# Hybrid attention step: split-precision projections, two attention branches, gated output projections

A Trainium2 kernel in Tile, and a series of changes to it. Each change is traced through the code, then its result is given.

The kernel normalizes 1,024 prompt rows and 64 sample rows, transposes them on the tensor engine and keeps them in SBUF as a high and a low float32r part. Its first phase runs six weight blocks of 256 columns, with nine row tiles in each; step (i, ti) is row tile number ti of block i. Products accumulate in PSUM, the scalar, vector and GPSIMD engines normalize and split them again, and DMAs issued from `SP` carry most operands to DRAM tiles for the later attention and output phases. Side work is placed at fixed steps: cache keys and `rel_bias` pass through the single slot of tag `ck`, and most cb values come from a scheme of seven block products. Dependency semaphores order the engines, and each tag's slots pass from tile to tile once the reads and writes of the earlier tile have finished.

## The inputs

The reference program's inputs, by name, type and shape:

~~~text
x_prompt: float32 [1, 1024, 1024]
x_sample: float32 [1, 64, 1024]
cache_sb_k: float32 [1, 1, 512, 8, 64]
cache_sb_v: float32 [1, 1, 512, 8, 64]
cache_cb_k: float32 [1, 1, 512, 8, 64]
cache_cb_v: float32 [1, 1, 512, 8, 64]
norm_w: float32 [1, 1024]
w_in: float32 [1, 1024, 6144]
q_norm_w: float32 [1, 64]
k_norm_w: float32 [1, 64]
rel_bias: float32 [1, 8, 257]
w_proj_sb: float32 [1, 512, 1024]
w_proj_cb: float32 [1, 512, 1024]
w_out: float32 [1, 1024, 1024]
~~~

## The kernel

This version passes the check below. Parts that the changes do not touch are left out, as marked.

~~~python
from contextlib import ExitStack
import concourse.bass as bass
import concourse.tile as tile
from concourse import mybir
from concourse._compat import with_exitstack
from concourse.masks import make_identity
F32 = mybir.dt.float32
F32R = mybir.dt.float32r
AF = mybir.ActivationFunctionType
OP = mybir.AluOpType
AX = mybir.AxisListType
PS = bass.MemoryType.PSUM
DR = bass.MemoryType.DRAM
D = 1024
KT = 8
NP = 1024
NS = 64
T = NP + NS
NT = 9
PAST = 512
NPAIR = 4
EPS = 1e-6
BIG = 1e30
CH = [(0, 384), (384, 768), (768, 1088)]
HF = T // 2
XC = [(0, 256), (256, HF)]
XO = 576
@with_exitstack
def hybrid_step_kernel(ctx: ExitStack, tc: tile.TileContext, x_prompt, x_sample, c_sbk, c_sbv, c_cbk, c_cbv,
# ... lines 30 to 32 left out
    V, A, G, TE, SP = nc.vector, nc.scalar, nc.gpsimd, nc.tensor, nc.sync
# ... lines 34 to 42 left out
    def rdma(out, in_):
        out, in_ = (a if isinstance(a, bass.AP) else a[:] for a in (out, in_))
        SP.dma_start(out.bitcast(F32), in_.bitcast(F32))
    def rows(t):
        return 128 if t < 8 else NS
    def tok(prompt, sample, t):
        return prompt[t * 128:(t + 1) * 128] if t < 8 else sample[:, :]
    def xc(t):
        return t * 128 if t < 4 else XO + (t - 4) * 128
    def pieces(a, b):
        out = []
        for c0, c1, n0 in ((0, 512, 0), (512, XO, NP), (XO, T, 512)):
            x, y = max(a, c0), min(b, c1)
            if x < y:
                out.append((x - a, n0 + x - c0, y - x))
        return out
    dram = ctx.enter_context(tc.tile_pool(name="dram", bufs=1, space=DR))
    d_sbv = dram.tile([T, 512], F32, name="d_sbv")
    d_dv = dram.tile([T + PAST, 512], F32, name="d_dv")
    d_cbv = dram.tile([T, 512], F32, name="d_cbv")
    d_qT = {b: [dram.tile([128, 2, T], F32R, name=f"d_q{b}T{p}") for p in range(NPAIR)] for b in ("sb", "cb")}
    d_kT = {b: [dram.tile([128, 2, T], F32R, name=f"d_k{b}T{p}") for p in range(NPAIR)] for b in ("sb", "cb")}
    d_cT = {b: [dram.tile([128, 2, PAST], F32R, name=f"d_c{b}T{p}") for p in range(NPAIR)] for b in ("sb", "cb")}
    d_z = {b: [dram.tile([128, T], F32, name=f"d_z{b}{p}") for p in range(NPAIR)] for b in ("sb", "cb")}
    d_g = {b: [dram.tile([128, T], F32, name=f"d_g{b}{u}") for u in range(KT)] for b in ("sb", "cb")}
    d_o = {b: [[dram.tile([128, w], F32, name=f"d_o{b}{p}{h}") for h, w in enumerate((768, T - 768))]
               for p in range(NPAIR)] for b in ("sb", "cb")}
    d_rb = [dram.tile([128, 768], F32, name=f"d_rb{h}") for h in range(8)]
    consts = ctx.enter_context(tc.tile_pool(name="consts", bufs=1))
    def pad(pool, n):
        pool.tile([128, n // 4], F32, name=f"pad{n}", bufs=1)
    pad(consts, 96)
    ident = consts.tile([128, 128], F32, name="ident")
    make_identity(nc, ident)
    pad(consts, 64)
    wpool = ctx.enter_context(tc.tile_pool(name="wp", bufs=2))
    turn = [0]
    def shifted(pool, shape, odd):
        o = 0 if turn[0] % 2 == odd else 32
        turn[0] += 1
        t = pool.tile([128, 1056], F32R, name="wlox", bufs=2)[:, o:o + 1024]
        if len(shape) == 4:
            return t.rearrange("p (s k n) -> p s k n", s=shape[1], k=shape[2])
        return t.rearrange("p (k n) -> p k n", k=shape[1])
    class Weights:
        def __init__(self):
            self.src, self.raw, self.sp = {}, {}, {}
        def load(self, key, pool, src, shape, extra="", nx=1):
            raw = pool.tile(shape, F32, name="wraw" + extra, bufs=nx if extra else 2)
            SP.dma_start(raw, src)
            self.raw[key] = (raw, pool, shape, extra)
        def hi(self, key, cuts=1):
            raw, pool, shape, extra = self.raw[key]
            h = pool.tile(shape, F32R, name="whi" + extra, bufs=2)
# ... lines 97 to 100 left out
        def lo(self, key, eng=None):
            raw, pool, shape, extra = self.raw.pop(key)
            h = self.sp[key][0]
            l = shifted(pool, shape, 0) if extra else pool.tile(shape, F32R, name="wlo", bufs=2)
            (eng or G).tensor_tensor(out=l, in0=raw, in1=h[:].bitcast(F32), op=OP.subtract)
            self.sp[key] = (h, l)
        def split(self, key, eng=None):
            self.hi(key)
            self.lo(key, eng)
    W = Weights()
    def load_unit(j):
        c = units[j][1]
        W.load(("u", j), wpool, w_in[:, c:c + 128].rearrange("(k p) n -> p k n", p=128), [128, KT, 128])
    xpool = ctx.enter_context(tc.tile_pool(name="xn", bufs=1, side="right"))
    x0 = xpool.tile([128, 4, T], F32R, name="xa")
    xm = xpool.tile([128, 2, 4, T], F32R, name="xm")
    x3 = xpool.tile([128, 4, T], F32R, name="xb")
    pad(xpool, 128)
    xhl = [[x0[:], xm[:, 0]], [xm[:, 1], x3[:]]]
    def xk(s, k):
        return xhl[s][k // 4][:, k % 4]
# ... lines 122 to 129 left out
    def put_t(dst, src):
        A.activation(dst[0], src, AF.Copy)
        V.tensor_tensor(out=dst[1], in0=src, in1=dst[0].bitcast(F32), op=OP.subtract)
    def make_t(tm, pool):
        x = lambda s, h, k, c: xhl[s][h][:, k, c * HF:(c + 1) * HF].bitcast(F32)
        t = lambda n, s, k: tm[n][s][:, k, :HF]
        held, raw = [], {}
        def put():
            while held:
                n, k, src = held.pop()
                put_t([t(n, s, k) for s in range(2)], src)
        def total(n, k, first, *rest):
            d = pool.tile([128, HF], F32, name="d")
# ... lines 143 to 148 left out
        def job(n, k):
            m, p = OP.subtract, OP.add
            if n in (0, 2):
                a, b = ((0, 1), (0, 0)) if n == 0 else ((1, 1), (0, 1))
# ... lines 153 to 164 left out
    psF = ctx.enter_context(tc.tile_pool(name="af", bufs=2, space=PS))
    with ExitStack() as ph:
        sx = ExitStack()
        natx = sx.enter_context(tc.tile_pool(name="natx", bufs=2))
        pn = ph.enter_context(tc.tile_pool(name="pn", bufs=2))
        tq = ph.enter_context(tc.tile_pool(name="tq", bufs=2))
        p1x = ExitStack()
        p1h = p1x.enter_context(tc.tile_pool(name="p1h", bufs=3))
        p1 = p1x.enter_context(tc.tile_pool(name="p1", bufs=2))
        p0x = ExitStack()
        p0 = p0x.enter_context(tc.tile_pool(name="p0", bufs=2))
        pad(pn, 64)
        xs = pn.tile([128, KT, 128], F32R, name="xs", bufs=1)
        pst = ExitStack()
        psA = pst.enter_context(tc.tile_pool(name="p1acc", bufs=1, space=PS))
        psT = pst.enter_context(tc.tile_pool(name="p1tr", bufs=2, space=PS))
        psK = pst.enter_context(tc.tile_pool(name="p1k", bufs=1, space=PS))
        TO = [8] + list(range(8))
        NB = [1024, 2560, 2816, 2048, 2304, 1280]
        NV = 3072
        nb = len(NB)
        xts, xns, hl, cks = {}, {}, {}, {}
        def load_x(t):
            xt = p0.tile([128, D], F32, name="xt", bufs=4)
            SP.dma_start(xt[:rows(t)], tok(x_prompt, x_sample, t))
            xts[t] = xt
        def load_nat(i, h):
            W.load((i, h), wpool if h == 0 else natx,
                   w_in[h * 512:(h + 1) * 512, NB[i]:NB[i] + 256].rearrange("(k p) n -> p k n", p=128),
                   [128, 4, 256], "" if h == 0 else "x")
        load_x(8)
        nw8 = pn.tile([8, 128], F32, name="nw8", bufs=1)
# ... lines 197 to 202 left out
        half = pn.tile([128, 8], F32, name="half", bufs=1)
        G.memset(half, -0.5)
        wqk = pn.tile([128, 2, 64], F32, name="wqk", bufs=1)
        rbs = {}
        def load_rb():
            rbs[0] = p1.tile([128, 8, 257], F32, name="ck", bufs=1)
            SP.dma_start(rbs[0], rel_bias[0:1].to_broadcast([128, 8, 257]))
        def make_rb(h):
            rb = rbs[0]
            rx = p1h.tile([128, 768], F32, name="rx", bufs=2)
            V.tensor_scalar(rx[:, 0:512], rb[:, h, 256:257].to_broadcast([128, 512]), -1.0, None, op0=OP.mult)
            V.tensor_scalar(rx[:, 512:768], rb[:, h, 255::-1], -1.0, None, op0=OP.mult)
            SP.dma_start(d_rb[h], rx)
        def rsqrt(dst, src, scale, n):
            G.tensor_scalar(dst, src, scale, EPS, op0=OP.mult, op1=OP.add)
            G.tensor_tensor(out=dst, in0=dst, in1=half[:src.shape[0], :n], op=OP.pow)
        rst = {}
        def prep_s(t):
            r = rows(t)
            sq = p0.tile([128, D], F32, name="sq", bufs=1)
            ms = p0.tile([128, 1], F32, name="ms", bufs=4)
            rst[t] = p0.tile([128, 1], F32, name="rs", bufs=4)
            A.activation(sq[:r], xts[t][:r], AF.Square, accum_out=ms[:r])
            rsqrt(rst[t][:r], ms[:r], 1.0 / D, 1)
        def prep_a(t, halves=(0, 1)):
            r = rows(t)
            if t not in xns:
                xns[t] = p0.tile([128, D], F32, name="xn", bufs=2)
            for hf in halves:
                c = slice(512 * hf, 512 * hf + 512)
                V.scalar_tensor_tensor(xns[t][:r, c], xts[t][:r, c], rst[t][:r], nw[:r, c], op0=OP.mult, op1=OP.mult)
            if halves[-1] == 1:
                del xts[t]
        def prep_b(t, between=None):
            r = rows(t)
            xn = xns.pop(t)
            for hf in range(2):
                pt = psT.tile([128, 4, 128], F32, name="pt")
                for k in range(4):
                    TE.transpose(pt[:, k, :r], xn[:r, (hf * 4 + k) * 128:(hf * 4 + k + 1) * 128], ident[:r, :r])
                if t == 8:
# ... lines 244 to 247 left out
                    V.tensor_tensor(out=s[:, :, 64:128], in0=pt[:, :, :r], in1=s[:, :, 0:64].bitcast(F32),
                                    op=OP.subtract)
                    continue
                h, l = (xhl[s][hf][:, :, xc(t):xc(t) + r] for s in range(2))
                A.activation(h, pt[:, :, :r], AF.Copy)
                V.tensor_tensor(out=l, in0=pt[:, :, :r], in1=h.bitcast(F32), op=OP.subtract)
        def fold(pool, ps):
            n = ps.shape[-1]
            lo = pool.tile([64, 256], F32, name="fl", bufs=1)
            A.activation(lo[:, :n], ps[64:128], AF.Copy)
            V.tensor_tensor(out=lo[:, :n], in0=ps[0:64], in1=lo[:, :n], op=OP.add)
            return lo
        def evac_nat(i, t, ps):
# ... lines 261 to 266 left out
            if grp == 2:
                v = ps if t == 8 else pn.tile([128, 256], F32, name="vst", bufs=3)
# ... lines 269 to 273 left out
            sq = p1.tile([128, 256], F32, name="sqn")
            ms = p1.tile([128, 4], F32, name="msn")
            rs = p1.tile([128, 4], F32, name="rsn", bufs=3)
            qn = p1.tile([128, 4, 64], F32, name="qn", bufs=5)
            A.activation(sq[:r], ps[:r, :], AF.Square)
            V.tensor_tensor(out=qn[:r], in0=ps[:r].rearrange("p (h d) -> p h d", d=64),
                            in1=wqk[:r, None, 1 if grp == 5 else 0, :].to_broadcast([r, 4, 64]), op=OP.mult)
            V.tensor_reduce(ms[:r], sq[:r].rearrange("p (h d) -> p h d", d=64), axis=AX.X, op=OP.add)
            rsqrt(rs[:r], ms[:r], 1.0 / 64, 4)
            return qn, rs
        def norm_nat(i, t, qn, rs):
            r = rows(t)
            n0 = NB[i] % 512
            isk = 1 if NB[i] // 512 == 5 else 0
            for h in range(4):
                A.activation(qn[:r, h], qn[:r, h], AF.Copy, scale=rs[:r, h:h + 1])
            if isk:
                if t == 8:
                    SP.dma_start(o_cbk_s[:, n0:n0 + 256], qn[:r].rearrange("p h d -> p (h d)"))
                elif t >= 4:
                    SP.dma_start(o_cbk_p[(t - 4) * 128:(t - 3) * 128, n0:n0 + 256],
                                 qn[:r].rearrange("p h d -> p (h d)"))
        def post_nat(i, t, qn):
            r = rows(t)
            c0 = NB[i]
            isk = 1 if c0 // 512 == 5 else 0
            p0 = (c0 % 512) // 128
            if t in (8, 4):
                hl[0] = p1h.tile([128, 2, 2, 576], F32R, name="hl", bufs=3)
            h = hl[0]
            pt = psK.tile([128, 2, 128], F32, name="pk")
            for j in range(2):
                TE.transpose(pt[:, j, :r], qn[:r].rearrange("p h d -> p (h d)")[:, j * 128:(j + 1) * 128],
                             ident[:r, :r])
            c = 512 if t == 8 else (t % 4) * 128
            o = slice(c, c + r)
            A.activation(h[:, :, 0, o], pt[:, :, :r], AF.Copy)
            V.tensor_tensor(out=h[:, :, 1, o], in0=pt[:, :, :r], in1=h[:, :, 0, o].bitcast(F32), op=OP.subtract)
            dst = (d_kT if isk else d_qT)["cb"]
            if t in (3, 7):
                for j in range(2):
# ... lines 315 to 317 left out
        def cache_load(b):
            src = c_sbk if b == "sb" else c_cbk
            ck = p1.tile([128, 4, 512], F32, name="ck", bufs=1)
            SP.dma_start(ck, src.rearrange("(t p) c -> p t c", p=128))
            cks[b] = ck
        def cache_pair(b, p):
            pt = psK.tile([128, 4, 128], F32, name="pc")
            for t in range(4):
                TE.transpose(pt[:, t], cks[b][:, t, p * 128:(p + 1) * 128], ident)
            h = p1.tile([128, 2, 512], F32R, name="hc", bufs=1)
            A.activation(h[:, 0], pt[:].rearrange("p t c -> p (t c)"), AF.Copy)
            V.tensor_tensor(out=h[:, 1], in0=pt[:].rearrange("p t c -> p (t c)"), in1=h[:, 0].bitcast(F32),
                            op=OP.subtract)
            rdma(d_cT[b][p], h)
        raws, blk, sums = {}, {}, {}
        def load_raw(n):
# ... lines 334 to 340 left out
            raws[n] = (natx if own else wpool).tile([128, 4, 256], F32, name="wrawx" if own else "wraw",
                                                    bufs=1 if own else 2)
            SP.dma_start(raws[n], w_in[h * 512:(h + 1) * 512, c:c + 256].rearrange("(k p) n -> p k n", p=128))
        def presum(n):
# ... lines 345 to 349 left out
            def total(x, y, op):
                d = ws.tile([128, 4, 128], F32, name="ws")
                V.tensor_tensor(out=d, in0=x, in1=y, op=op)
                return d[:]
            if s == 1:
                sums[1] = total(r1[:, :, b], r2[:, :, b], OP.add)
                sums[2] = total(sums[1], r1[:, :, a], OP.subtract)
            elif s == 4:
                sums[3] = total(r1[:, :, a], r1[:, :, b], OP.subtract)
                load_raw(2 * i + 3)
            else:
                sums[4] = total(r2[:, :, a], sums[2], OP.subtract)
        def prep(n):
            i, s = divmod(n, 7)
# ... lines 364 to 378 left out
            elif s in (2, 4):
                t = natx.tile(shape, F32R, name="whix", bufs=2)
            else:
                t = wpool.tile(shape, F32R, name="whi" if s == 5 else "wlo", bufs=2)
            A.activation(t[:, 0], src, AF.Copy)
            G.tensor_tensor(out=t[:, 1], in0=src, in1=t[:, 0].bitcast(F32), op=OP.subtract)
            blk[n] = t
            if s == 6:
                load_raw(2 * i + 4)
        quad, comb, made = {}, [], {}
        def load_quad(h, w, pool, name, bufs):
            quad[h, w] = pool.tile([128, 4, 256], F32, name=name, bufs=bufs)
            SP.dma_start(quad[h, w], w_in[h * 512:(h + 1) * 512, NV + 256 * w:NV + 256 * w + 256]
                         .rearrange("(k p) n -> p k n", p=128))
        def split_quad(src, eng=None):
            n = len(comb)
            pool, x = ((wpool, ""), (natx, "x"))[n % 2]
            h = pool.tile([128, 4, 256], F32R, name="whi" + x, bufs=2)
            A.activation(h, src, AF.Copy)
            l = shifted(pool, [128, 4, 256], 0) if x else pool.tile([128, 4, 256], F32R, name="wlo", bufs=2)
            (eng or G).tensor_tensor(out=l, in0=src, in1=h[:].bitcast(F32), op=OP.subtract)
            comb.append((h, l))
        load_x(3)
        idle = psK.tile([128, 4, 128], F32, name="pc")
        def beat(n):
            for k in range(n):
                TE.matmul(idle[:, k % 4], ident, ident, start=True, stop=True)
        beat(4)
        nwt = pn.tile([128, 8], F32, name="nwt", bufs=1)
        spread = [psF.tile([128, 512], F32, name="acc") for c in range(2)]
# ... lines 409 to 411 left out
        nw = p0.tile([128, D], F32, name="nw", bufs=1)
        for c in range(2):
            for k in range(4):
                TE.transpose(spread[c][:, k * 128:(k + 1) * 128],
                             nwt[:, 4 * c + k:4 * c + k + 1].to_broadcast([128, 128]), ident)
            V.tensor_copy(nw[:, c * 512:(c + 1) * 512], spread[c])
        beat(5)
# ... lines 419 to 442 left out
        def product(ps, t, ns, k, n, first, last):
            w = W.sp[i, k // 4][n // (ns - 1)][:, k % 4]
            x = xs[:, k] if t == 8 else xk(n % 2, k)[:, xc(t):xc(t) + rows(t)]
            TE.matmul(ps, x, w, start=first, stop=last)
        tms = [None] * 4
        jobs_at = [(2, 0), (2, 3), (2, 6), (3, 0), (3, 4), (3, 7), (4, 1), (4, 4)]
        def open_t(ns):
            tp = sx.enter_context(tc.tile_pool(name=f"tp{ns[0]}", bufs=1, side="right"))
            for n in ns:
                tms[n] = [tp.tile([128, 4, XO], F32R, name=f"t{n}{s}") for s in "hl"]
            if ns[0] == 0:
                pad(tp, 128)
        for i in range(nb):
# ... lines 456 to 459 left out
            for ti, t in enumerate(TO):
                r = rows(t)
                last = (i, ti) >= (nb - 1, NT - 3)
                ps = (psA if ti % 3 == 2 and not last else psF).tile([128, 512], F32, name="acc")[:, :256]
                ns = 2 if t == 8 else 3
                steps = [(k, n) for k in range(KT) for n in range(ns)]
                if i == 0:
                    steps.sort(key=lambda e: (e[1], e[0]))
                    if ti == 0:
                        part8, steps = steps[12:], steps[:12]
                for m, (k, n) in enumerate(steps):
                    if i == 0 and m == (4, 20, 18, 14, 10, 6, 2, 0, -1)[ti]:
                        ready(ti)
                    if i == 0 and ti == 1 and m == 8:
                        for m8, e in enumerate(part8):
                            product(ps8, 8, 2, *e, False, m8 == 3)
                    product(ps, t, ns, k, n, m == 0, ti + i > 0 and m == len(steps) - 1)
                if i == 0 and ti == 0:
                    ps8 = ps
                    continue
                if i == 0 and ti == 1:
                    evac_nat(0, 8, ps8)
                if len(pend) >= 3 or (pend and pend[0][0] < i and (ti > 3 or i == nb - 1)):
                    post_nat(*pend.pop(0))
                got = evac_nat(i, t, ps)
# ... lines 485 to 488 left out
                if i == 0:
                    if ti == 2:
                        load_nat(1, 0)
                        load_nat(1, 1)
                        SP.dma_start(wqk[:, 0], q_norm_w[0:1, :].to_broadcast([128, 64]))
                        SP.dma_start(wqk[:, 1], k_norm_w[0:1, :].to_broadcast([128, 64]))
                if ti in (3, 6) and i > 0 or ti in (6, 7) and i == 0:
                    h = 1 if ti == (6 if i else 7) else 0
                    if i + 1 < nb:
                        W.split((i + 1, h), V if i == 0 and h else None)
                    if i + 2 < nb:
                        load_nat(i + 2, h)
                    elif i + 2 == nb:
                        load_quad(h, 0, *((natx, "wrawx", 1) if h else (wpool, "wraw", 2)))
                if (i, ti) == (0, 4):
                    load_rb()
                if (9 * i + ti - 9) % 2 == 0 and 0 <= 9 * i + ti - 9 < 16:
                    make_rb((9 * i + ti - 9) // 2)
                if i == nb - 1 and ti == 1:
                    load_quad(0, 1, wpool, "wraw", 2)
                    load_quad(1, 1, pn, "q11", 1)
# ... lines 510 to 512 left out
                if i == nb - 1 and ti == 3:
# ... lines 514 to 517 left out
                    nu = ph.enter_context(tc.tile_pool(name="nu", bufs=2))
                    wsx = ExitStack()
                    wn = wsx.enter_context(tc.tile_pool(name="wn", bufs=1))
                    split_quad(quad[0, 0])
                if (i, ti) == (nb - 1, 6):
                    made[1], made[2] = (wn.tile([128, 4, 256], F32, name=f"s{n}") for n in (1, 2))
                    V.tensor_tensor(out=made[1], in0=quad[0, 1], in1=quad[1, 1], op=OP.add)
                    V.tensor_tensor(out=made[2], in0=made[1], in1=quad[0, 0], op=OP.subtract)
                    split_quad(made[2], V)
                    V.tensor_tensor(out=quad[0, 0], in0=quad[0, 0], in1=quad[0, 1], op=OP.subtract)
                if (i, ti) in jobs_at or i == nb - 1 and ti >= 4:
                    next(tjobs)
                if (i, ti) in ((2, 6), (3, 7)):
                    cache_load("sb" if i == 2 else "cb")
                if i in (3, 4) and ti in (1, 3, 5, 7):
                    cache_pair("sb" if i == 3 else "cb", ti // 2)
                if (i, ti) in ((1, 1), (1, 5)):
                    for s in range(2):
                        h = ti // 4
                        for c in range(2):
                            o = 512 + c * 32
                            G.tensor_copy(xhl[s][h][:, :, o:o + 32],
                                          xs[:, 4 * h:4 * h + 4, 64 * s + 32 * c:64 * s + 32 * c + 32])
                if (i, ti) == (1, 0):
                    V.tensor_scalar(wqk[:, 0], wqk[:, 0], -0.125, None, op0=OP.mult)
        pst.close()
        psB = sx.enter_context(tc.tile_pool(name="a2p", bufs=1, space=PS))
        def put_v(w, half, c, src):
            n = slice(256 * w, 256 * w + 256)
            for tt, v in enumerate(src):
                a = half * 480 + 32 + c * 256 + 128 * tt
                r = min(128, 512 - a) if half == 0 else 128
                SP.dma_start(d_cbv[a:a + r, n], v[:r])
                if half:
                    SP.dma_start(o_cbv_p[a - 512:a - 384, n], v)
                elif r < 128:
                    SP.dma_start(d_cbv[NP:NP + 32, n], v[96:128])
                    SP.dma_start(o_cbv_s[0:32, n], v[96:128])
        def sample(w, h, ws_):
            if h == 0:
                made["a", w] = psF.tile([128, 512], F32, name="acc")[:, :256]
# ... lines 559 to 571 left out
        SUM = {1: 1, 2: 0, 4: 2, 5: 3}
        USE = (0, 1, 2, 3, 5, 6, 7)
        bank, s1, u2 = {}, {}, {}
        for s in range(7):
            if s == 0:
                split_quad(made[1])
                split_quad(quad[1, 0])
                sample(0, 0, comb[0])
            elif s == 1:
                split_quad(quad[0, 1])
            elif s == 2:
                split_quad(quad[0, 0], V)
            elif s == 3:
                V.tensor_tensor(out=made[2], in0=quad[1, 0], in1=made[2], op=OP.subtract)
                split_quad(quad[1, 1])
                load_raw(0)
                load_raw(1)
                sample(0, 1, comb[3])
            elif s == 4:
                split_quad(made[2])
                sample(1, 0, comb[4])
            elif s == 5:
                sample(1, 1, comb[6])
                wsx.close()
                ws = sx.enter_context(tc.tile_pool(name="ws", bufs=3, side="right"))
# ... lines 597 to 602 left out
            for c in range(2):
                if s < 3:
                    bank["1231223"[s], c] = psB.tile([128, 512], F32, name=f"b{'1231223'[s]}{c}")
# ... lines 606 to 613 left out
                if s == 0:
                    s1[c] = nu.tile([128, 512], F32, name="s1")
                    A.activation(s1[c], ps, AF.Copy)
                elif s == 1:
                    u2[c] = nu.tile([128, 512], F32, name="u2")
                    V.tensor_tensor(out=u2[c], in0=ps, in1=s1[c], op=OP.add)
                elif s == 3:
                    v = nu.tile([128, 512], F32, name="o")
                    A.activation(v, ps, AF.Copy)
                    put_v(0, 0, c, two(v))
                elif s == 4:
                    v = nu.tile([128, 512], F32, name="o")
# ... lines 626 to 634 left out
                if 2 * s + c < 3:
                    next(tjobs)
        assert not list(tjobs)
    with ExitStack() as ph:
        up = ph.enter_context(tc.tile_pool(name="a2u", bufs=3))
        LEAD, HB = 5, 4
        later = []
        def soon(n, f):
            later.append([n, f])
        def step():
            for e in later[:]:
                e[0] -= 1
                if e[0] < 0:
                    later.remove(e)
                    e[1]()
        def stores(pair, half, c, src, dst):
            a, b = XC[c]
            for o, n0, n in pieces(half * HF + a, half * HF + b):
                pair(dst[..., n0:n0 + n], src[..., o:o + n])
        def emit(i, w, half, c, src, ps):
# ... lines 655 to 657 left out
            if kind in ("sig", "silu", "copy"):
                sg = up.tile([128, 2, 288], F32R, name="hl", bufs=HB)[:, 0].bitcast(F32)
                A.activation(sg[:, :n], src[:, :n], AF.Copy if kind == "copy" else AF.Sigmoid)
                if kind == "silu":
                    V.tensor_tensor(out=sg[:, :n], in0=sg[:, :n], in1=src[:, :n], op=OP.mult)
                soon(0, lambda: stores(plain, half, c, sg[:, :n], arg[w][:]))
                return
            h = up.tile([128, 2, 288], F32R, name="hl", bufs=HB)
            A.activation(h[:, 0, :n], src[:, :n], AF.Copy)
            V.tensor_tensor(out=h[:, 1, :n], in0=src[:, :n], in1=h[:, 0, :n].bitcast(F32), op=OP.subtract)
            p = arg + w
            dst = (d_kT if kind == "k" else d_qT)["sb"][p]
# ... lines 670 to 673 left out
            if ps:
                kf = up.tile([128, 288], F32, name="kf", bufs=2)
                V.tensor_copy(kf[:, :n], src[:, :n])
            def out():
                pt = psF.tile([128, 512], F32, name="acc")
                ko = up.tile([128, 256], F32, name="ko", bufs=4)
# ... lines 680 to 687 left out
                if len(cuts) > 2:
                    kos = up.tile([32, 128], F32, name="kos", bufs=4)
# ... lines 690 to 703 left out
        def dv_load(r0, rows_, cur, prev, c):
            a, b = (up.tile([128, n], F32, name=x, bufs=m)[:, :256] for x, n, m in (("ko", 256, 4), ("kf", 288, 2)))
# ... lines 706 to 715 left out
        def dv_sub():
            r0, r, c, a, b = dvs.pop(0)
            G.tensor_tensor(out=a[:r], in0=a[:r], in1=b[:r], op=OP.subtract)
            soon(0, lambda: SP.dma_start(d_dv[r0:r0 + r, c], a[:r]))
        dv_jobs = []
# ... lines 721 to 726 left out
        def dv_step(load):
            if load and dv_jobs:
                dv_load(*dv_jobs.pop(0))
            elif not load and (len(dvs) > 1 or dvs and not dv_jobs):
                dv_sub()
# ... lines 732 to 739 left out
        BANK = "1231223"
        for i in range(len(pairs)):
            bank, s1, u2, u3 = {}, {}, {}, {}
            for s in range(7):
# ... lines 744 to 754 left out
                for c, (a, b) in enumerate(XC):
                    m = b - a
                    if s < 3:
                        bank[BANK[s], c] = psB.tile([128, 512], F32, name=f"b{BANK[s]}{c}")
# ... lines 759 to 763 left out
                    if s == 0:
                        s1[c] = up.tile([128, 288], F32, name="s1")
                        A.activation(s1[c][:, :m], ps[:, :m], AF.Copy)
                    elif s in (1, 4):
                        u = up.tile([128, 288], F32, name="u2" if s == 1 else "u3")
# ... lines 769 to 787 left out
    ak = att.enter_context(tc.tile_pool(name="ak", bufs=2))
    pad(ak, 64)
    am = att.enter_context(tc.tile_pool(name="am", bufs=2))
    pad(am, 64)
    psZ = att.enter_context(tc.tile_pool(name="az", bufs=3, space=PS))
    psT = att.enter_context(tc.tile_pool(name="at", bufs=2, space=PS))
    psO = att.enter_context(tc.tile_pool(name="ao", bufs=1, space=PS))
    ab = att.enter_context(tc.tile_pool(name="ab", bufs=1))
    sbx = ExitStack()
    ax = sbx.enter_context(tc.tile_pool(name="axs", bufs=2))
    imp = ax.tile([128, NP], F32, name="imp", bufs=1)
    G.memset(imp[:, 0:896], 0.0)
    V.tensor_tensor_scan(imp[:, 896:1024], ident, ident, 0.0, op0=OP.max, op1=OP.max)
    ims = ax.tile([128, 576], F32, name="ims", bufs=1)
# ... lines 802 to 804 left out
    vl = ax.tile([128, NPAIR, 16], F32, name="vl", bufs=1)
    vrow = ax.tile([16, 512], F32, name="vrow", bufs=1)
    def load_vl():
        SP.dma_start(vrow[0:8], d_sbv[0:NP].rearrange("(t q) c -> t q c", q=128)[:, 127])
        SP.dma_start(vrow[8:9], d_sbv[T - 1:T])
    def make_vl():
        pt = psT.tile([128, 4, 128], F32, name="pt")
        for p in range(NPAIR):
            TE.transpose(pt[:, p, 0:9], vrow[0:9, p * 128:(p + 1) * 128], ident[0:9, 0:9])
        V.tensor_copy(vl[:, :, 0:9], pt[:, :, 0:9])
# ... lines 815 to 823 left out
    def store_later(dst, src, n=0):
        deferred.append((0, lambda: G.dma_start(dst, src)))
    def place_k(dst, src, o0, o1, a, b):
        for hd in range(2):
            for m in range(2):
                rdma(dst[m * 64:m * 64 + 64, hd, a:b], src[hd * 64:hd * 64 + 64, m, o0:o1])
# ... lines 830 to 838 left out
    sqs = am.tile([128, 2, 128], F32R, name="sqs", bufs=1)
    G.memset(sqs[:].bitcast(F32), 0.0)
    def alloc_q(key, ci):
        if ci == 3:
            SQ[key, 3] = sqs
        else:
            n = min(CH[ci][1], NP) - CH[ci][0]
            SQ[key, ci] = am.tile([128, 4, n], F32R, name=f"sq{ci}", bufs=2 if ci == 2 else 1)
        return SQ[key, ci]
    def alloc_k(key, s):
        if s:
            KS[key, 1] = ak.tile([128, 2, 576], F32R, name="kss", bufs=1)
        else:
            KS[key, 0] = ak.tile([128, 2, NP], F32R, name="ks", bufs=2)
        return KS[key, s]
    def load_v(b, p):
        src, cache, n0 = (d_dv, d_dv[NP:NP + PAST], NP + PAST) if b == "sb" else (d_cbv, c_cbv, NP)
        c = slice(p * 128, (p + 1) * 128)
        vp = am.tile([128, 8, 128], F32, name="vp", bufs=2)
        vs = am.tile([128, 5, 128], F32, name="vs", bufs=1)
# ... lines 859 to 862 left out
    def load_q(b, p, ci):
        x, y = CH[ci] if ci < 3 else (NP, T)
        if ci < 3:
            y = min(y, NP)
        place_q(alloc_q((b, p), ci), d_qT[b][p][:], x, y)
    def load_k(b, p, s):
        if s:
            ks = alloc_k((b, p), 1)
            rdma(ks[:, :, 0:512], d_cT[b][p])
            rdma(ks[:, :, 512:576], d_kT[b][p][:, :, NP:T])
        else:
            place_k(alloc_k((b, p), 0), d_kT[b][p][:], 0, NP, 0, NP)
    def ev_act(func, dst, ci, a, b, ps):
        n = b - a
        sg = am.tile([128, 384], F32, name="sg", bufs=3)
        A.activation(sg[:, :n], ps[:, :n], func)
        for o, n0, m in pieces(a, b):
            store_later(dst[:, n0:n0 + m], sg[:, o:o + m])
    KIND = {"ev_act": ev_act}
# ... lines 882 to 897 left out
    def run_fill():
        for j, (kind, c, args) in enumerate(units):
            wh, wl = W.sp.pop(("u", j))
            for ci, (a, b) in enumerate(CH):
                ps = psF.tile([128, 512], F32, name="acc")
                for k in range(KT):
                    for n, (w, x) in enumerate(((wh, 0), (wh, 1), (wl, 0))):
                        TE.matmul(ps[:, :b - a], w[:, k], xk(x, k)[:, a:b], start=k == 0 and n == 0,
                                  stop=k == KT - 1 and n == 2)
                        if ci == k == n == 0 and j + 1 == len(units):
                            load_og("sb", 0, late["y"])
                            late["tbx"] = ExitStack()
                            late["tbp"] = late["tbx"].enter_context(tc.tile_pool(name="tbp", bufs=1, side="right"))
# ... lines 911 to 926 left out
        late["tbt"] = xpool.tile([128, KT, T], F32, name="xm")
# ... lines 928 to 931 left out
    def og(b, s, p):
        return xhl[s][s][:, p] if b == "sb" else late["og"][s][:, p]
    def tb(u):
        return late["tbt"][:, u]
    def load_proj(i):
        if i < 8:
# ... lines 938 to 942 left out
            raw = wpool.tile([128, 4, 256], F32, name="wraw")
# ... lines 944 to 948 left out
    def load_og(b, ci, stage, ps=range(NPAIR)):
        a, e = CH[ci]
        for p in ps:
            if b == "sb":
                ots[ci, p] = stage.tile([128, 384], F32, name="ot", bufs=4)
            elif p % 2 == 0:
                t = stage.tile([128, 2, 384], F32, name="ot", bufs=2)
# ... lines 956 to 958 left out
    def og_hi(b, ci, p):
        a, e = CH[ci]
        A.activation(og(b, 0, p)[:, a:e], ots[ci, p][:, :e - a], AF.Copy)
    def og_lo(b, ci, p):
        a, e = CH[ci]
        ot = ots.pop((ci, p))
        (V if p % 2 and (b, ci) not in (("cb", 0), ("cb", 1)) else G).tensor_tensor(out=og(b, 1, p)[:, a:e], in0=ot[:, :e - a],
                                          in1=og(b, 0, p)[:, a:e].bitcast(F32), op=OP.subtract)
    def make_og(b, ci):
        for p in range(NPAIR):
            og_hi(b, ci, p)
            og_lo(b, ci, p)
    gts = {}
    def load_gate(pool, name, key, us, ci):
        a, e = CH[ci]
        gts[key] = pool.tile([128, 2, 384], F32, name=name, bufs=2)
        for w, d in enumerate(us):
            SP.dma_start(gts[key][:, w, :e - a], d[:, a:e])
    def proj_sb(pool):
# ... lines 978 to 981 left out
        for j, (i, ci) in enumerate(order):
# ... lines 983 to 989 left out
            for uu in range(2):
                cw = slice(uu * 128, uu * 128 + 128)
                ps = psF.tile([128, 512], F32, name="acc")
# ... lines 993 to 1005 left out
    def load_gcb(j):
        if j < 12:
            i, ci = divmod(j, 3)
            load_gate(*((late["tbp"], "gt") if j % 4 < 2 else (late["y"], "ot")), ("cb", j),
                      (d_g["cb"][i], d_g["cb"][i + 4]), ci)
    def sig(j):
        if j < 12:
            a, e = CH[j % 3]
            t = gts["cb", j][:, :, :e - a]
            A.activation(t, t, AF.Sigmoid)
    def proj_cb(j):
# ... lines 1017 to 1028 left out
        if ci:
            ps = late["psB"].tile([128, 2, 512], F32, name=f"b{ci + 1}")
            pp = [ps[:, uu] for uu in range(2)]
        else:
            pp = [late["psA"].tile([128, 512], F32, name=f"b1{uu}") for uu in range(2)]
# ... lines 1034 to 1045 left out
    def kept(u, a, e):
        hh, hl = late["h"][u // 4]
        return hh[:, u % 4, a:e], hl[:, u % 4, a:e], tb(u)[:, a:e]
    def keep_hi(j):
        i, ci = divmod(j, 3)
        a, e = CH[ci]
        for u, z in ((i, 512), (i + 4, NP)):
            if a < min(e, z):
                hh, _, f = kept(u, a, min(e, z))
                A.activation(hh, f, AF.Copy)
    def keep_lo(j):
        i, ci = divmod(j, 3)
        a, e = CH[ci]
        for u, z in ((i, 512), (i + 4, NP)):
            if a < min(e, z):
                hh, hl, f = kept(u, a, min(e, z))
                G.tensor_tensor(out=hl, in0=f, in1=hh.bitcast(F32), op=OP.subtract)
    def sums_h(k):
        f, tk = late["tbt"], late["tk"][k]
        x = lambda h, c: f[:, k + 4 * h, 512 * c:512 * c + 512]
        d = [psF.tile([128, 512], F32, name="acc")[:] for _ in range(2)]
        def high(n):
            for j in range(2):
                A.activation(tk[:, 0, n + j], d[j], AF.Copy)
        def low(n):
            for j in range(2):
                V.tensor_tensor(out=tk[:, 1, n + j], in0=d[j], in1=tk[:, 0, n + j].bitcast(F32), op=OP.subtract)
# ... lines 1073 to 1107 left out
    def qk(i):
# ... lines 1109 to 1113 left out
        be = am.tile([128, NP], F32, name="be", bufs=5)
# ... lines 1115 to 1118 left out
        if b == "cb":
            kp = am.tile([128, 4], F32, name="sm", bufs=6)
            bt = BI[2 * p + hd] if t < 8 else BI["s", p]
            off = 0 if t == 8 else 640 - n
        for j, (x, y) in enumerate(hs):
            z = psZ.tile([128, 512], F32, name="z")
# ... lines 1125 to 1136 left out
    def soft(i):
        n = band(*seq[i][::2])[1]
        be, kp = st[i]
        j = 1 if n > 512 else 0
        A.activation(be[:, :n], be[:, :n], AF.Exp, bias=kp[:, j:j + 1], scale=-1.0, accum_out=kp[:, 2:3])
# ... lines 1142 to 1152 left out
    def wbase(b, j):
        return max(0, 2 * j - 4) if b == "cb" and j < 4 else 0
    flip = [0]
    def tr(i):
# ... lines 1157 to 1167 left out
        for g, kbs in groups.items():
            wk = (b, p, j, hd, g)
            if wk not in wT:
                wT[wk] = ak.tile([128, 4, 256], F32, name="wT", bufs=6)
            w = wT[wk]
            pt = psT.tile([128, 4, 128], F32, name="pt")
# ... lines 1174 to 1188 left out
    def load_z(b, p, j):
        zt = ak.tile([128, 256], F32, name="zt", bufs=4)
        nq = 256 if j < 4 else 64
        SP.dma_start(zt[:, :nq], d_z[b][p][:, 256 * j:256 * j + nq])
        zts[b, p, j] = zt
    def av(b, p, j):
        o = psO.tile([128, 256], F32, name="o")
# ... lines 1196 to 1247 left out
    def load_bias(h):
        bt = ab.tile([128, 640], F32, name="bias", bufs=4)
# ... lines 1250 to 1254 left out
        if h % 2:
            bs = BI["s", h // 2] = ab.tile([128, 576], F32, name="bsm", bufs=1)
# ... lines 1257 to 1268 left out
    FP = 180
# ... lines 1270 to 1279 left out
    LAG = 4
    avq = []
    for i in range(len(seq) + LAG + 2):
        m = 0
        if i < len(seq):
            b, p, t, hd = seq[i]
            if b == "cb" and p == 0 and t == 8 and hd == 0:
                sbx.close()
                yst = ExitStack()
                late["y"] = yst.enter_context(tc.tile_pool(name="ay", bufs=2))
# ... lines 1290 to 1325 left out
    hp = ctx.enter_context(tc.tile_pool(name="hp", bufs=1))
    wslot = lambda n, dt=F32: hp.tile([128, 4, 256], dt, name=f"wo{n}")
# ... lines 1328 to 1330 left out
    tk = late["tk"] = [hp.tile([128, 2, 4, 512], F32R, name=f"tk{k}") for k in range(3)]
    late["h"] = {0: [hp.tile([128, 4, 512], F32R, name=f"h0{s}") for s in "hl"]}
    m4 = ExitStack()
    gp = m4.enter_context(tc.tile_pool(name="ogc", bufs=1))
    late["og"] = [gp.tile([128, NPAIR, T], F32R, name=f"og{s}") for s in range(2)]
    late["y"] = m4.enter_context(tc.tile_pool(name="p4", bufs=2))
    oraw, oblk, osum = {}, {}, {}
    def w_quarter(i, r, w):
        c = 512 * i + 256 * w
        return w_out[512 * r:512 * r + 512, c:c + 256].rearrange("(k p) n -> p k n", p=128)
    def load_ow(n, pool, name, bufs=None):
        oraw[n] = pool.tile([128, 4, 256], F32, name=name, bufs=bufs)
        SP.dma_start(oraw[n], w_quarter(*n))
    _lp = load_proj
    def load_proj(i):
        if i < 8:
            _lp(i)
        else:
            load_ow((0, i - 8, 0), wpool, "wraw", 2)
    OP_ = [0, 3, 2, 1, 4, "b", 5, 6]
    def prep_o(n, eng=G):
# ... lines 1352 to 1356 left out
        def total(name, x, y, op):
            d = (late["ev"][1][:, 8:12] if name is None
                 else late["ow2"].tile([128, 4, 256], F32, name=name, bufs=1)[:])
            V.tensor_tensor(out=d, in0=x, in1=y, op=op)
            return d
# ... lines 1362 to 1371 left out
        if q % 4 < 2:
            h, l = (wpool.tile([128, 4, 256], F32R, name=x, bufs=2) for x in ("whi", "wlo"))
# ... lines 1374 to 1379 left out
    for ci in range(3):
# ... lines 1381 to 1383 left out
        if ci == 2:
# ... lines 1385 to 1387 left out
            late["h"][1] = [xpool.tile([128, 4, T], F32R, name=f"x{s}") for s in "ab"]
# ... lines 1389 to 1394 left out
    psA = late["psA"] = ctx.enter_context(tc.tile_pool(name="o5", bufs=1, space=PS))
    late["psB"] = m4.enter_context(tc.tile_pool(name="p5", bufs=1, space=PS))
# ... lines 1397 to 1420 left out
    psB = ctx.enter_context(tc.tile_pool(name="o6", bufs=1, space=PS))
    ow1 = late["ow"] = ctx.enter_context(tc.tile_pool(name="ow1", bufs=2))
    s1 = [ow1.tile([128, 2, 256], F32, name="s1", bufs=2) for _ in range(2)]
    hs = ow1.tile([128, KT, 128], F32R, name="hs", bufs=1)
    load_ow((0, 0, 1), ow1, "qraw", 2)
    load_ow((0, 1, 1), ow1, "qraw", 2)
    ow = late["ow2"] = ctx.enter_context(tc.tile_pool(name="ow2", bufs=2))
    slots = [ow.tile([128, 2, 256], F32, name="xr", bufs=2) for _ in range(2)]
    osum[1] = wsum[2][:]
    tk.append(ow1.tile([128, 2, 4, 512], F32R, name="tk3", bufs=1))
    def parts_hs():
        f = late["tbt"][:, :, NP:T]
        A.activation(hs[:, :, 0:64], f, AF.Copy)
        G.tensor_tensor(out=hs[:, :, 64:128], in0=f, in1=hs[:, :, 0:64].bitcast(F32), op=OP.subtract)
    def last_sums():
# ... lines 1436 to 1445 left out
        late["ev"] = xpool.tile([128, 34, 256], F32, name="xm")
        late["ev"] = [late["ev"][:, 17 * j:17 * j + 17] for j in range(2)]
    xrs = {}
    def load_r(i, w, half, c=0, eng=A):
        cs = slice(512 * i + 256 * w, 512 * i + 256 * w + 256)
        if half is None:
            xrs[i, w, None, 0] = ow.tile([64, 256], F32, name="xs", bufs=1)
# ... lines 1453 to 1458 left out
    def store_y(i, w, half, c, y):
        cs = slice(512 * i + 256 * w, 512 * i + 256 * w + 256)
        a = 512 * half + 256 * c
        A.dma_start(y_p[a:a + 256, cs].rearrange("(t q) n -> q t n", q=128), y)
# ... lines 1463 to 1466 left out
    OB = {0: 1, 1: 2, 2: 3, 3: 1, 4: 2, 5: 2, 6: 3}
# ... lines 1468 to 1470 left out
    def parts():
        ev, ev2 = late["ev"]
        return ([ev[:, 2 * c:2 * c + 2] for c in range(2)], [ev[:, 4 + 2 * c:6 + 2 * c] for c in range(2)],
                [e[:, 12 + 2 * j:14 + 2 * j] for j in range(2) for e in (ev, ev2)])
    for i in range(2):
# ... lines 1476 to 1478 left out
        for q, s in enumerate(OP_):
# ... lines 1480 to 1493 left out
            for c in range(2) if s != "b" else ():
                if s < 3:
                    bank[OB[s], c] = (psB if s else psA).tile([128, 2, 256], F32, name=f"b{OB[s]}{c}")
# ... lines 1497 to 1535 left out
            for s_, wh, wl in ([] if n == 0 else [(0,) + first, (3, wh, wl)] if n == 1 else
# ... lines 1537 to 1539 left out
                if r == 0:
                    sam[w] = (psB.tile([128, 2, 256], F32, name="b20")[:, 0] if n < 2
                              else psF.tile([128, 512], F32, name="acc")[:, :256])
# ... lines 1543 to 1546 left out
                if r == 1:
                    cs = slice(512 * i + 256 * w, 512 * i + 256 * w + 256)
                    lo = ow.tile([64, 256], F32, name="fl", bufs=1)
# ... lines 1550 to 1565 left out
_INS = ['x_prompt', 'x_sample', 'cache_sb_k', 'cache_sb_v', 'cache_cb_k', 'cache_cb_v', 'norm_w', 'w_in',
        'q_norm_w', 'k_norm_w', 'rel_bias', 'w_proj_sb', 'w_proj_cb', 'w_out']
_OUTS = [(1, 1024, 1024), (1, 64, 1024),
         (1, 1, 1024, 8, 64), (1, 1, 1024, 8, 64), (1, 1, 512, 8, 64), (1, 1, 512, 8, 64),
         (1, 1, 64, 8, 64), (1, 1, 64, 8, 64), (1, 1, 64, 8, 64), (1, 1, 64, 8, 64)]
def kernel(**inputs):
# ... lines 1572 to 1577 left out
    for name in _INS:
        a = _np.ascontiguousarray(inputs[name])
        arrays[f"in_{name}_dram"] = a
        args.append(nc.dram_tensor(f"in_{name}_dram", a.shape, mybir.dt.from_np(a.dtype),
                                   kind="ExternalInput").ap())
    for i, shape in enumerate(_OUTS):
        args.append(nc.dram_tensor(f"out_{i}_dram", shape, F32, kind="ExternalOutput").ap())
# ... lines 1585 to 1589 left out
~~~

## The check

Each version is built for the chip and then run in the instruction-level simulator with its race detector on. The run must end, and the outputs must be finite and agree with the reference within bounds. A version can fail by a data race (a PSUM bank conflict among them), a semaphore race, a deadlock, NaN or inf, wrong values, a read of memory that it has not written, or a refusal by the build. The simulator fills memory that was never written with NaN and refuses most reads of bytes that still belong to an earlier tile. Tile gives a tile its slot at its first write; tiles of one tag take their slots in the order in which the code first writes them, while other ready work may be reordered; a deadlock over slots is found when the kernel is built.

## Change 1, to the kernel above

~~~diff
--- before.py
+++ after.py
@@ -209,7 +209,7 @@
             SP.dma_start(rbs[0], rel_bias[0:1].to_broadcast([128, 8, 257]))
         def make_rb(h):
             rb = rbs[0]
-            rx = p1h.tile([128, 768], F32, name="rx", bufs=2)
+            rx = p1h.tile([128, 768], F32, name="rx", bufs=3)
             V.tensor_scalar(rx[:, 0:512], rb[:, h, 256:257].to_broadcast([128, 512]), -1.0, None, op0=OP.mult)
             V.tensor_scalar(rx[:, 512:768], rb[:, h, 255::-1], -1.0, None, op0=OP.mult)
             SP.dma_start(d_rb[h], rx)
@@ -500,10 +500,10 @@
                         load_nat(i + 2, h)
                     elif i + 2 == nb:
                         load_quad(h, 0, *((natx, "wrawx", 1) if h else (wpool, "wraw", 2)))
-                if (i, ti) == (0, 4):
+                if (i, ti) == (4, 2):
                     load_rb()
-                if (9 * i + ti - 9) % 2 == 0 and 0 <= 9 * i + ti - 9 < 16:
-                    make_rb((9 * i + ti - 9) // 2)
+                if 0 <= 9 * i + ti - 40 < 8:
+                    make_rb(9 * i + ti - 40)
                 if i == nb - 1 and ti == 1:
                     load_quad(0, 1, wpool, "wraw", 2)
                     load_quad(1, 1, pn, "q11", 1)
~~~

The change gives `rx` a third buffer, moves `load_rb()` to (4, 2) and runs `make_rb` in eight consecutive steps from (4, 4). Two things are to be checked: whether the single `ck` slot can pass from `cks["cb"]` to `rbs[0]` with every `cache_pair("cb", p)` read served and no circular wait, and whether all eight `make_rb` calls come before `p1` and `p1h` close.

`cks["cb"]` is loaded at (3, 7) and read by `cache_pair("cb", p)` at (4, 1), (4, 3), (4, 5) and (4, 7). `load_rb()` at (4, 2) asks for the same tag, `ck` with `bufs=1`, so its DMA waits for pairs 1 to 3. At (4, 4) `make_rb(0)` puts a read of `rbs[0]` on the Vector queue, which the Trainium skill, page "PSUM — Partial Sum Buffer", calls strict FIFO.

At (4, 5) the transposes of `post_nat` take the one `pk` slot, but the `V.tensor_tensor` that reads it stands behind `make_rb(0)`. At (4, 6) the next `post_nat` waits for that slot. `tc.manual_schedule()` keeps each engine's instructions in the order written, so the transposes of `cache_pair("cb", 3)` at (4, 7), the last readers of `cks["cb"]`, stand behind it. The circle closes: `ck`, `make_rb(0)`, `pk`, pair 3, `ck`.

The eight `make_rb` calls run from (4, 4) to (5, 2), before the last block's `ti == 3` branch. Their placement against the pools is not what stops the build.

Verdict: it deadlocks.

Result: the version deadlocked.

~~~text
DeadlockException: Deadlock detected!
Tile ck_2149 (needed by I-2150, InstDMACopy from kernel.py::209) is waiting for a slot of tag 'ck' (without tag= or offset=, a tile's tag is its name) of pool 'p1' (bufs=1); all of that tag's slots are held by ck_1951.
Tile pk_2347 (needed by I-2348, InstMatmult from kernel.py::306) is waiting for a slot of tag 'pk' (without tag= or offset=, a tile's tag is its name) of pool 'p1k' (bufs=1); all of that tag's slots are held by pk_2291.
If the tiles on a line above must be live at the same time, raise bufs= for their tag or give some of them another tag.
  line 1585, in kernel: with _tile.TileContext(nc) as tc:
~~~

## Change 2, to the kernel above

This one passes the check and is taken as given; a later change starts from it.

~~~diff
--- before.py
+++ after.py
@@ -209,7 +209,7 @@
             SP.dma_start(rbs[0], rel_bias[0:1].to_broadcast([128, 8, 257]))
         def make_rb(h):
             rb = rbs[0]
-            rx = p1h.tile([128, 768], F32, name="rx", bufs=2)
+            rx = p1h.tile([128, 768], F32, name="rx", bufs=3)
             V.tensor_scalar(rx[:, 0:512], rb[:, h, 256:257].to_broadcast([128, 512]), -1.0, None, op0=OP.mult)
             V.tensor_scalar(rx[:, 512:768], rb[:, h, 255::-1], -1.0, None, op0=OP.mult)
             SP.dma_start(d_rb[h], rx)
~~~

## Change 3, to the kernel above

~~~diff
--- before.py
+++ after.py
@@ -285,8 +285,9 @@
             r = rows(t)
             n0 = NB[i] % 512
             isk = 1 if NB[i] // 512 == 5 else 0
-            for h in range(4):
-                A.activation(qn[:r, h], qn[:r, h], AF.Copy, scale=rs[:r, h:h + 1])
+            V.tensor_tensor(out=qn[:r], in0=qn[:r], in1=rs[:r, :, None].to_broadcast([r, 4, 64]), op=OP.mult)
+            V.tensor_tensor(out=qn[:r], in0=qn[:r], in1=wqk[:r, None, isk, :].to_broadcast([r, 4, 64]),
+                            op=OP.mult)
             if isk:
                 if t == 8:
                     SP.dma_start(o_cbk_s[:, n0:n0 + 256], qn[:r].rearrange("p h d -> p (h d)"))
@@ -299,7 +300,7 @@
             isk = 1 if c0 // 512 == 5 else 0
             p0 = (c0 % 512) // 128
             if t in (8, 4):
-                hl[0] = p1h.tile([128, 2, 2, 576], F32R, name="hl", bufs=3)
+                hl[0] = p1.tile([128, 2, 2, 576], F32R, name="hl", bufs=3)
             h = hl[0]
             pt = psK.tile([128, 2, 128], F32, name="pk")
             for j in range(2):
~~~

The change replaces the four `A.activation` scalings in `norm_nat` with two `V.tensor_tensor` multiplies, by `rs` and by `wqk`, and allocates `hl` from `p1` instead of `p1h`. Two things are to be checked: whether `evac_nat` and `norm_nat` together apply `rs` and `wqk` to `qn` exactly once each, and whether `hl` in `p1` fits and stays allocated until the last `post_nat` store.

`evac_nat` writes `qn` as `ps` times `wqk[:r, None, 1 if grp == 5 else 0, :]`, so the norm weight is already in `qn` when `norm_nat` starts. The four activations applied only `rs[:r, h:h + 1]`. The new code multiplies by `rs` once and then by `wqk[:r, None, isk, :]`, the same row again.

The factor `rs` is therefore applied once and `wqk` twice. Keys of blocks 1 and 2 carry `k_norm_w` squared, and `o_cbk_s` and `o_cbk_p` are stored from this `qn`. For the queries of blocks 3 and 4, row 0 was scaled by -0.125 at (1, 0), so the factor becomes 0.015625 with `q_norm_w` squared, and the cb scores change sign and size.

`hl` has three slots of 2 * 2 * 576 * 4 = 9,216 bytes per partition. Both `p1h` and `p1` are entered on `p1x`, so 27,648 bytes move between two pools that end together; sum and lifetime stay the same. The move is harmless, but the cb key outputs and everything computed from the cb scores are wrong.

Verdict: it gives wrong values.

Result: the version gave wrong values.

~~~text
output 0 (1, 1024, 1024): relative error 3.465e-01 (under 2e-2 is asked for); farthest at (0, 703, 559): -0.6016579270362854 for 1.5572541952133179
output 1 (1, 64, 1024): relative error 4.042e-01 (under 2e-2 is asked for); farthest at (0, 26, 313): 0.2071397304534912 for 2.232985734939575
output 2 (1, 1, 1024, 8, 64): relative error 6.041e-07 (under 2e-2 is asked for); farthest at (0, 0, 571, 2, 6): 0.6850719451904297 for 0.6850676536560059
output 3 (1, 1, 1024, 8, 64): relative error 4.912e-07 (under 2e-2 is asked for); farthest at (0, 0, 733, 0, 55): -2.942362070083618 for -2.9423580169677734
output 4 (1, 1, 512, 8, 64): relative error 5.330e-02 (under 2e-2 is asked for); farthest at (0, 0, 340, 2, 63): -4.702816963195801 for -4.229411602020264
[cut]
~~~

## Change 4, on top of change 2

~~~diff
--- before.py
+++ after.py
@@ -500,10 +500,10 @@
                         load_nat(i + 2, h)
                     elif i + 2 == nb:
                         load_quad(h, 0, *((natx, "wrawx", 1) if h else (wpool, "wraw", 2)))
-                if (i, ti) == (0, 4):
+                if (i, ti) == (4, 2):
                     load_rb()
-                if (9 * i + ti - 9) % 2 == 0 and 0 <= 9 * i + ti - 9 < 16:
-                    make_rb((9 * i + ti - 9) // 2)
+                if 0 <= 9 * i + ti - 40 < 8:
+                    make_rb(9 * i + ti - 40)
                 if i == nb - 1 and ti == 1:
                     load_quad(0, 1, wpool, "wraw", 2)
                     load_quad(1, 1, pn, "q11", 1)
@@ -519,18 +519,20 @@
                     wsx = ExitStack()
                     wn = wsx.enter_context(tc.tile_pool(name="wn", bufs=1))
                     split_quad(quad[0, 0])
-                if (i, ti) == (nb - 1, 6):
+                if (i, ti) == (nb - 1, 8):
                     made[1], made[2] = (wn.tile([128, 4, 256], F32, name=f"s{n}") for n in (1, 2))
                     V.tensor_tensor(out=made[1], in0=quad[0, 1], in1=quad[1, 1], op=OP.add)
                     V.tensor_tensor(out=made[2], in0=made[1], in1=quad[0, 0], op=OP.subtract)
                     split_quad(made[2], V)
-                    V.tensor_tensor(out=quad[0, 0], in0=quad[0, 0], in1=quad[0, 1], op=OP.subtract)
                 if (i, ti) in jobs_at or i == nb - 1 and ti >= 4:
                     next(tjobs)
-                if (i, ti) in ((2, 6), (3, 7)):
-                    cache_load("sb" if i == 2 else "cb")
-                if i in (3, 4) and ti in (1, 3, 5, 7):
-                    cache_pair("sb" if i == 3 else "cb", ti // 2)
+                if (i, ti) in ((0, 4), (2, 3)):
+                    cache_load("sb" if i == 0 else "cb")
+                at = {(1, 1): 0, (1, 4): 1, (1, 7): 2, (2, 1): 3}
+                if (i, ti) in at:
+                    cache_pair("sb", at[i, ti])
+                if (i - 2, ti) in at:
+                    cache_pair("cb", at[i - 2, ti])
                 if (i, ti) in ((1, 1), (1, 5)):
                     for s in range(2):
                         h = ti // 4
@@ -580,7 +582,8 @@
             elif s == 1:
                 split_quad(quad[0, 1])
             elif s == 2:
-                split_quad(quad[0, 0], V)
+                V.tensor_tensor(out=quad[0, 0], in0=quad[0, 0], in1=quad[0, 1], op=OP.subtract)
+                split_quad(quad[0, 0])
             elif s == 3:
                 V.tensor_tensor(out=made[2], in0=quad[1, 0], in1=made[2], op=OP.subtract)
                 split_quad(quad[1, 1])
~~~

The change moves the cache loads and pairs earlier, the `rel_bias` work later, the `made` block to (5, 8), and the `quad[0, 0]` subtraction to `s == 2`. Two things are to be checked: whether each `ck` tile's reads finish before the next tile needs the slot, and whether `quad[0, 0]` and `quad[0, 1]` still hold their loaded values when that subtraction runs.

`cache_load("sb")` stands at (0, 4), with its pairs at (1, 1), (1, 4), (1, 7) and (2, 1). `cache_load("cb")` stands at (2, 3), with its pairs at (3, 1), (3, 4), (3, 7) and (4, 1). `load_rb()` follows at (4, 2), and `make_rb` reads it from (4, 4) to (5, 2). Every read of a `ck` tile stands in the code before the next tile's first write, so a load that waits for the one slot waits only for earlier work. No needed read is queued behind it.

`quad[0, 0]` is loaded at (4, 3) and `quad[0, 1]` at (5, 1), into the two `wraw` slots of `wpool`. The split at (5, 3), the sums at (5, 8) and the split at `s == 1` only read them. `load_raw`, the next user of that tag, is first called at `s == 3`. At `s == 2` the subtraction therefore has both loaded blocks. It still runs once, after `made[2]` has used the unreduced `quad[0, 0]`, and the split of the difference is still number 5 in `comb`.

Verdict: it passes the check.

Result: the version passed the check.

## Change 5, on top of change 4

~~~diff
--- before.py
+++ after.py
@@ -582,8 +582,7 @@
             elif s == 1:
                 split_quad(quad[0, 1])
             elif s == 2:
-                V.tensor_tensor(out=quad[0, 0], in0=quad[0, 0], in1=quad[0, 1], op=OP.subtract)
-                split_quad(quad[0, 0])
+                split_quad(quad[0, 0], V)
             elif s == 3:
                 V.tensor_tensor(out=made[2], in0=quad[1, 0], in1=made[2], op=OP.subtract)
                 split_quad(quad[1, 1])
~~~

The change drops the `V.tensor_tensor` subtraction at `s == 2` and has `split_quad(quad[0, 0], V)` compute the low part on the vector engine. Two things are to be checked: whether `quad[0, 0]` holds the block that the `s == 2` products require when `split_quad` reads it, and whether the low part written by `V` gets its slot only after the earlier split's readers finish.

In the version it starts from, the only line that subtracts `quad[0, 1]` from `quad[0, 0]` is the deleted one. Before `s == 2`, `quad[0, 0]` is loaded at (4, 3), split at (5, 3) and read for `made[2]` at (5, 8); nothing else writes it. Splits number 0 and 1 are made at (5, 3) and (5, 8), 2 and 3 at `s == 0`, 4 at `s == 1`, so this one is `comb[5]`, and it now equals `comb[0]`.

`USE = (0, 1, 2, 3, 5, 6, 7)` gives `comb[5]` to the product at `s == 4`. With a, b, c, d for the four quads, the seven weights were a, b+d-a, b+d, c, a-b, d, a+c-b-d; the fifth is now a. Its operand, `SUM[4]`, is unchanged, so the product is off by that operand times `quad[0, 1]`.

Index 5 is odd, so the parts go to the two-slot tags `whix` and `wlox`. A slot is reused after its readers whichever engine writes, so `V` is safe there. The cb values that `put_v` stores from this product are wrong.

Verdict: it gives wrong values.

Result: the version gave wrong values.

~~~text
output 0 (1, 1024, 1024): relative error 1.652e-01 (under 2e-2 is asked for); farthest at (0, 740, 877): -0.5636167526245117 for 0.5417791604995728
output 1 (1, 64, 1024): relative error 1.094e-06 (under 2e-2 is asked for); farthest at (0, 37, 705): -0.16911616921424866 for -0.16912941634655
output 2 (1, 1, 1024, 8, 64): relative error 6.041e-07 (under 2e-2 is asked for); farthest at (0, 0, 571, 2, 6): 0.6850719451904297 for 0.6850676536560059
output 3 (1, 1, 1024, 8, 64): relative error 4.912e-07 (under 2e-2 is asked for); farthest at (0, 0, 733, 0, 55): -2.942362070083618 for -2.9423580169677734
output 4 (1, 1, 512, 8, 64): relative error 4.420e-07 (under 2e-2 is asked for); farthest at (0, 0, 114, 1, 24): -2.1769256591796875 for -2.176928997039795
[cut]
~~~

## Change 6, on top of change 4

~~~diff
--- before.py
+++ after.py
@@ -500,10 +500,10 @@
                         load_nat(i + 2, h)
                     elif i + 2 == nb:
                         load_quad(h, 0, *((natx, "wrawx", 1) if h else (wpool, "wraw", 2)))
-                if (i, ti) == (4, 2):
+                if (i, ti) == (0, 4):
                     load_rb()
-                if 0 <= 9 * i + ti - 40 < 8:
-                    make_rb(9 * i + ti - 40)
+                if (9 * i + ti - 9) % 2 == 0 and 0 <= 9 * i + ti - 9 < 16:
+                    make_rb((9 * i + ti - 9) // 2)
                 if i == nb - 1 and ti == 1:
                     load_quad(0, 1, wpool, "wraw", 2)
                     load_quad(1, 1, pn, "q11", 1)
~~~

The change returns `load_rb()` to (0, 4) and the `make_rb` calls to every second step from (1, 0), keeping the early cache loads and pairs. Two things are to be checked: whether the single `ck` slot can pass from `rbs[0]` to `cks["sb"]` without a circular wait between `make_rb` and `cache_pair`, and whether the `cb` load at (2, 3) leaves every `cache_pair("sb", p)` read intact.

In step (0, 4) `load_rb()` stands before `cache_load("sb")`, and tag `ck` of `p1` has `bufs=1`. `rbs[0]` takes the slot, and the DMA into `cks["sb"]` waits for its last read. The eight `make_rb` calls fall at (1, 0), (1, 2), (1, 4), (1, 6), (1, 8), (2, 1), (2, 3) and (2, 5).

At (1, 1) the transposes of `cache_pair("sb", 0)` need `cks["sb"]`, and the pair's `V.tensor_tensor` needs the transposes. `tc.manual_schedule()` keeps the vector engine's instructions in the order written, so `make_rb(1)` at (1, 2) and the six calls after it stand behind that subtract. Their reads of `rbs[0]` never run, the slot is never released, and the load that the transposes need never starts. The build jams even earlier, because the waiting load also holds `SP`. The stores of the `vst` tiles of (0, 5), (0, 6) and (0, 7), in lines left out, stand behind it, so all three `vst` slots stay full and the activation that fills the `vst` of (0, 8) blocks ScalarE, whose instructions also keep the order written. The `AF.Square` of `evac_nat` at (1, 0) stands behind that activation, and the `V.tensor_reduce` that needs it stands before `make_rb(0)`, so not even that read of `rbs[0]` runs.

The `cb` load at (2, 3) follows all four `sb` pairs in the code, the last at (2, 1), so it would take no tile from them. The circle closes before it.

Verdict: it deadlocks.

Result: the version deadlocked.

~~~text
DeadlockException: Deadlock detected!
Tile ck_551 (needed by I-552, InstDMACopy from kernel.py::321) is waiting for a slot of tag 'ck' (without tag= or offset=, a tile's tag is its name) of pool 'p1' (bufs=1); all of that tag's slots are held by ck_549.
Tile vst_731 (needed by I-732, InstActivation from kernel.py::270) is waiting for a slot of tag 'vst' (without tag= or offset=, a tile's tag is its name) of pool 'pn' (bufs=3); all of that tag's slots are held by vst_601, vst_647, vst_696.
If the tiles on a line above must be live at the same time, raise bufs= for their tag or give some of them another tag.
  line 1588, in kernel: with _tile.TileContext(nc) as tc:
~~~

## Change 7, to the kernel above

~~~diff
--- before.py
+++ after.py
@@ -446,6 +446,7 @@
             TE.matmul(ps, x, w, start=first, stop=last)
         tms = [None] * 4
         jobs_at = [(2, 0), (2, 3), (2, 6), (3, 0), (3, 4), (3, 7), (4, 1), (4, 4)]
+        rb_at = [(1, 0), (1, 1), (1, 3), (1, 4), (1, 6), (1, 7), (2, 0), (2, 1)]
         def open_t(ns):
             tp = sx.enter_context(tc.tile_pool(name=f"tp{ns[0]}", bufs=1, side="right"))
             for n in ns:
@@ -492,6 +493,8 @@
                         load_nat(1, 1)
                         SP.dma_start(wqk[:, 0], q_norm_w[0:1, :].to_broadcast([128, 64]))
                         SP.dma_start(wqk[:, 1], k_norm_w[0:1, :].to_broadcast([128, 64]))
+                if ti == 2 and i in (2, 3):
+                    cache_load("sb" if i == 2 else "cb")
                 if ti in (3, 6) and i > 0 or ti in (6, 7) and i == 0:
                     h = 1 if ti == (6 if i else 7) else 0
                     if i + 1 < nb:
@@ -502,8 +505,8 @@
                         load_quad(h, 0, *((natx, "wrawx", 1) if h else (wpool, "wraw", 2)))
                 if (i, ti) == (0, 4):
                     load_rb()
-                if (9 * i + ti - 9) % 2 == 0 and 0 <= 9 * i + ti - 9 < 16:
-                    make_rb((9 * i + ti - 9) // 2)
+                if (i, ti) in rb_at:
+                    make_rb(rb_at.index((i, ti)))
                 if i == nb - 1 and ti == 1:
                     load_quad(0, 1, wpool, "wraw", 2)
                     load_quad(1, 1, pn, "q11", 1)
@@ -632,7 +635,7 @@
                 elif s == 6:
                     V.tensor_tensor(out=u2[c], in0=ps, in1=u2[c], op=OP.add)
                     put_v(0, 1, c, two(u2[c]))
-                if 2 * s + c < 3:
+                if (s, c) in ((0, 0), (0, 1), (2, 0)):
                     next(tjobs)
         assert not list(tjobs)
     with ExitStack() as ph:
~~~

The change respaces the `make_rb` calls through `rb_at`, adds `cache_load` calls at (2, 2) and (3, 2), and moves one `next(tjobs)` to `(2, 0)`. Two things are to be checked: whether the single `ck` slot serves all four cache loads with every `cache_pair` read intact and no circular wait, and whether the last `tjobs` step writes its `tms` operand before any product reads it.

`rb_at` ends at (2, 1), so `rbs[0]` is free for the load at (2, 2). The load at (2, 6) replaces `cks["sb"]`, and its tile takes the one `ck` slot. `cache_load("cb")` at (3, 2) wants that slot while `cache_pair("sb", p)` has run only for (3, 1); (3, 3), (3, 5) and (3, 7) remain. The Trainium skill, page "DMA: Bandwidth & Descriptors", puts a DMA's wait on the issuing sequencer, so `SP` stops there.

Pair 1 at (3, 3) fills `hc`, `bufs=1`, but its `rdma` stands behind the waiting load. Pair 2 at (3, 5) cannot write `hc`, and its activation blocks ScalarE, whose instructions `tc.manual_schedule()` keeps in the order written. The `post_nat` activation of (3, 6) then never reads `pk`, so the `pk` of (3, 7) gets no slot. Pair 3's transposes stand after it on the tensor engine, `cks["sb"]` stays held, and the circle is closed.

`next(tjobs)` still runs three times in the `s` loop, the last at `(s, c)` equal to (2, 0), before `s == 4` and `s == 5`, where `SUM` names operands 2 and 3. The build stops on the slots.

Verdict: it deadlocks.

Result: the version deadlocked.

~~~text
DeadlockException: Deadlock detected!
Tile ck_1728 (needed by I-1729, InstDMACopy from kernel.py::321) is waiting for a slot of tag 'ck' (without tag= or offset=, a tile's tag is its name) of pool 'p1' (bufs=1); all of that tag's slots are held by ck_1494.
Tile hc_1888 (needed by I-1889, InstActivation from kernel.py::328) is waiting for a slot of tag 'hc' (without tag= or offset=, a tile's tag is its name) of pool 'p1' (bufs=1); all of that tag's slots are held by hc_1786.
Tile pk_1966 (needed by I-1967, InstMatmult from kernel.py::306) is waiting for a slot of tag 'pk' (without tag= or offset=, a tile's tag is its name) of pool 'p1k' (bufs=1); all of that tag's slots are held by pk_1917.
If the tiles on a line above must be live at the same time, raise bufs= for their tag or give some of them another tag.
[cut]
~~~
